# A change to a kernel

A Trainium2 kernel in raw Bass. Each change is traced through the code before it is run; then its result is given, and at the end why.

## The inputs

From the reference program:

~~~python
D_MODEL = 1024
BATCH = 1
SEQ = 2048
DEPTH = 1
HEAD_DIM = 64
ROPE_THETA = 10000.0
RMS_EPS = 1e-6
NEG_INF = -1e30
DIL_PAIRS = ((128, 1), (512, 4), (2048, 16))
DIL_HEADS = 4
DIL_TOTAL_HEADS = len(DIL_PAIRS) * DIL_HEADS
DIL_W = DIL_TOTAL_HEADS * HEAD_DIM
DIL_BLOCK = 64
SWA_Q_HEADS = 8
SWA_KV_HEADS = 2
SWA_WINDOW = 128
SWA_BLOCK = 128
SWA_QW = SWA_Q_HEADS * HEAD_DIM
SWA_KVW = SWA_KV_HEADS * HEAD_DIM
N_BRANCHES = 2
IN_SPLITS = tuple(int(v) for v in np.cumsum([DIL_W, DIL_W, DIL_W, SWA_QW, SWA_KVW, SWA_KVW, D_MODEL]))
IN_WIDTH = 3 * DIL_W + SWA_QW + 2 * SWA_KVW + N_BRANCHES * D_MODEL
MOE_GROUPS = 4
EXPERTS_PER_GROUP = 8
N_EXPERTS = MOE_GROUPS * EXPERTS_PER_GROUP
TOP_K = 2
D_EXPERT = 512
MOE_BLOCK = 128
N_MOD = 6
kernel_name = 'hybrid_dilated_swa_hmoe_adaln_encoder'
_drawn_inputs = setup_inputs
def setup_inputs(seed: int = 0) -> dict:
    key = jax.random.key(seed)
    ks = jax.random.split(key, 20)
    f32 = jnp.float32
    nrm = lambda k, shape, fan: jax.random.normal(k, shape, f32) * (fan ** -0.5)
    L, D = DEPTH, D_MODEL
    return {
        'x': jax.random.normal(ks[0], (BATCH, SEQ, D), f32),
        'c': jax.random.normal(ks[1], (BATCH, D), f32),
        'positions': jnp.broadcast_to(jnp.arange(SEQ, dtype=jnp.int32), (BATCH, SEQ)),
        'w_ada': nrm(ks[2], (L, D, N_MOD * D), D),
        'b_ada': 0.02 * jax.random.normal(ks[3], (L, N_MOD * D), f32),
        'g_mix': 1.0 + 0.05 * jax.random.normal(ks[4], (L, D), f32),
        'w_in': nrm(ks[5], (L, D, IN_WIDTH), D),
        'sink_logits': jax.random.normal(ks[6], (L, SWA_Q_HEADS), f32),
        'w_branch_a': nrm(ks[7], (L, DIL_HEADS * HEAD_DIM, D), DIL_HEADS * HEAD_DIM),
        'w_branch_b': nrm(ks[8], (L, SWA_QW, D), SWA_QW),
        'w_out': nrm(ks[9], (L, D, D), D),
        'g_ffn': 1.0 + 0.05 * jax.random.normal(ks[10], (L, D), f32),
        'w_group': nrm(ks[11], (L, D, MOE_GROUPS), D),
        'b_group': 0.01 * jax.random.normal(ks[12], (L, MOE_GROUPS), f32),
        'w_route': nrm(ks[13], (L, D, N_EXPERTS), D),
        'b_route': 0.01 * jax.random.normal(ks[14], (L, N_EXPERTS), f32),
        'w_expert_gate': nrm(ks[15], (L, N_EXPERTS, D, D_EXPERT), D),
        'w_expert_up': nrm(ks[16], (L, N_EXPERTS, D, D_EXPERT), D),
        'w_expert_down': nrm(ks[17], (L, N_EXPERTS, D_EXPERT, D), D_EXPERT),
        'g_final': 1.0 + 0.05 * jax.random.normal(ks[18], (D,), f32),
    }
def setup_inputs(seed=0):
    import zlib
    import numpy as np
    out = dict(_drawn_inputs(seed))
    spreads = {}
    factors = {'sink_logits': 8.0, 'b_group': 3.189, 'b_route': 3.824}
    for name, (base, spread) in spreads.items():
        noise = np.random.default_rng([zlib.crc32(name.encode()), seed]).standard_normal(out[name].shape)
        drawn = base * np.exp(spread * noise) if base else spread * noise
        out[name] = __import__('jax').numpy.asarray(drawn.astype(out[name].dtype))
    for name, factor in factors.items():
        out[name] = (out[name] * factor).astype(out[name].dtype)
    return out
~~~

## The kernel

This version passes the check below. Parts that the changes do not touch are left out, as marked.

~~~python
import numpy as np
import concourse.bass as bass
from concourse import mybir
from contextlib import ExitStack
F32 = mybir.dt.float32
F32R = mybir.dt.float32r
BF16 = mybir.dt.bfloat16
F16 = mybir.dt.float16
I32 = mybir.dt.int32
ALU = mybir.AluOpType
ACT = mybir.ActivationFunctionType
AX = mybir.AxisListType
# ... lines 13 to 64 left out
        self.eng, self.sem, self.n = eng, sem, 0
# ... lines 66 to 82 left out
def body(nc, A, out, ctx, debug):
# ... lines 84 to 292 left out
    def sem(name):
        if name not in sems:
            sems[name] = ctx.enter_context(nc.semaphore(name))
        return sems[name]
# ... lines 297 to 353 left out
    def pair_loop(eng, pair):
        with eng.Fori(0, TT // 4 - 1) as i:
            for c in range(2):
                pair(i, c, True)
        for c in range(2):
            pair(TT // 4 - 1, c, c == 0)
# ... lines 360 to 366 left out
    def _(sp):
# ... lines 368 to 455 left out
        with sp.Fori(0, TT // 4 - 1) as i:
            for c in range(2):
                pair = 2 * i + c
                sp.wait_ge(sem("oa_ready"), pair + 1)
                dilated_in(pair + 2, c)
                sp.wait_ge(sem("oT_done"), 2 * pair + 3)
                windowed_in(pair + 2, c)
                merge_out(pair, c)
# ... lines 464 to 469 left out
        def chunk(q, cc, more):
# ... lines 471 to 474 left out
            if more:
# ... lines 476 to 568 left out
        def last_round(q, more):
            for r in range(ROUND):
                t = ROUND * q + r
                if more:
# ... lines 573 to 704 left out
    def _(act):
# ... lines 706 to 723 left out
        def scale_row(t):
            act.wait_ge(sem("rstd"), t // ROUND + 1)
            wait(act, sem("xT_done"), t - 1)
            nc.scalar.activation(xn[t % 2][:], x_round[t // ROUND % 2][:, t % ROUND, :], ACT.Copy, scale=rstd1[:, t % ROUND:t % ROUND + 1]).then_inc(sem("xn_ready"), 1)
        squares(0)
        act.wait_ge(sem("reduced"), 2)
        nc.scalar.activation(sin_t[:], ang[:], ACT.Sin).then_inc(sem("angles_ready"), 1)
        nc.scalar.activation(cos_t[:], turn[:], ACT.Sin).then_inc(sem("angles_ready"), 1)
        for j in range(TT // 2):
            scale_row(2 * j)
            scale_row(2 * j + 1)
            for n in (2 * j, 2 * j + 1):
                raise_piece(n, n % 2)
            if j % 2 == 1 and (j + 1) // 2 < ROUNDS:
                squares((j + 1) // 2)
        act.wait_ge(sem("h_all"), TT)
        act.wait_ge(sem("rows_out"), 16 * (MOD_CHUNKS - NORM_FROM))
        raise_tile(0, 0, 0)
        act.wait_ge(sem("attn_consts"), 1)
        def take_projection(T, c, g):
            act.wait_ge(sem("proj_done"), T + 1)
            wait(act, sem("rot_done"), T)
            t = tile_of(T)
            src = bank[c]
            nq = 256 if g < 3 else 320
            nc.scalar.activation(qk_raw[:, 0:nq], src[:, 0:nq], ACT.Copy)
            if g < 3:
                nc.scalar.activation(v_dil[HD:P, ds(t, 1), :], src[0:HD, 256:384].rearrange("p (a m) -> p a m", a=1), ACT.Copy)
                last = nc.scalar.activation(v_dil[0:HD, ds(t + 1, 1), :], src[HD:P, 256:384].rearrange("p (a m) -> p a m", a=1), ACT.Copy)
            else:
                last = nc.scalar.activation(v_swa[:, ds(t + 1, 1), :], src[:, 320:384].rearrange("p (a m) -> p a m", a=1), ACT.Copy)
            last.then_inc(sem("proj_evicted"), 1)
        def step(T, c, gs, loads):
            if gs[0] is not None:
                raise_tile(T + 1, 1 - c, gs[0])
            if loads and not (isinstance(T, int) and T + TT >= PASSES * TT):
                raise_piece(T + TT, c)
            g2, g3 = gs[3], gs[4]
            def probs_T(u):
                n = unit(g3, T - 3, u)
                act.wait_ge(sem("eT_done"), n + 1)
                w = 256 if g3 < 3 else 384
                src = E_ps[:, 0, :] if g3 < 3 else E_ps[:, :, 0:384]
                if g3 < 3:
                    src = src.rearrange("p (h w) -> p h w", h=2)
                nc.scalar.activation(eT[:, :, 0:w], src, ACT.Copy).then_inc(sem("eT_ready"), 1)
            def exponentials(u):
                n = unit(g2, T - 2, u)
                act.wait_ge(sem("max_ready"), n + 1)
                w = 256 if g2 < 3 else 384
                row = o_row[c][u]
                for h in range(2):
                    last = nc.scalar.activation(e_sb[u][:, h, 0:w], e_sb[u][:, h, 0:w], ACT.Exp, bias=row[:, h, HD:HD + 1],
                                                scale=SCALE, accum_out=row[:, h, HD + 1:HD + 2])
                if g2 == 3:
                    last = nc.scalar.activation(esk[c][u][:], snk[c][u][:], ACT.Exp)
                last.then_inc(sem("exp_done"), 1)
            if g3 is not None:
                probs_T(0)
            if g3 == 3:
                probs_T(1)
            if gs[1] is not None:
                take_projection(T, c, gs[1])
            if g2 is not None:
                for u in units(g2):
                    exponentials(u)
        schedule(act, step)
        def raise_gate(n, c):
            act.wait_ge(sem("gates_done"), n + 1)
            for j in range(2):
                act.wait_ge(sem(f"g_in{j}"), 16 * (n + 1))
                cols = slice(j * (GATE_COLS // 2), (j + 1) * (GATE_COLS // 2))
                nc.scalar.activation(g_hi[c][:, cols], g_raw[j][:], ACT.Copy).then_inc(sem("g_hi_ready"), 1)
        def raise_chunk(q, k, cc):
            nc.scalar.activation(x_hi[cc][:, ds(k, 1), :], hT[:, ds(k, 1), ds(q * CHUNK, CHUNK)], ACT.Copy).then_inc(sem("x_hi_ready"), 1)
        act.wait_ge(sem("o_done"), SWA_T0 + 2 * TILES_PER_GROUP)
        raise_gate(0, 0)
        act.sem_inc(sem("oT_ready"), 2)
        def weights(pair, c):
            act.wait_ge(sem("wg_in"), pair + 1)
            nc.scalar.activation(wg[c][:], wg[c][:], ACT.Exp).then_inc(sem("wg_exp"), 1)
        def merge_pair(i, c, more):
            pair = 2 * i + c
            if more:
                weights(pair + 1, 1 - c)
            raise_chunk(0, pair, 0)
            act.wait_ge(sem(f"oT_out{c}"), 16 * (i + 1))
            for u in range(2):
                act.wait_ge(sem("oT_done"), 2 * pair + u + 2)
                cols = slice(u * P, (u + 1) * P)
                nc.scalar.activation(oT[c][:, 0:2, cols], PS[2 * u][:, 0:2 * P].rearrange("p (k s) -> p k s", k=2), ACT.Copy)
                nc.scalar.activation(oT[c][:, 2:OUT_K, cols], PS[2 * u + 1][:, 0:4 * P].rearrange("p (k s) -> p k s", k=4), ACT.Copy).then_inc(sem("oT_ready"), 1)
        weights(0, 0)
        pair_loop(act, merge_pair)
        def gate_chunk(q, cc, more):
            act.wait_ge(sem("o_in"), 16 * (q + 1))
            nc.scalar.activation(o_hi[cc][:], o_in[cc][:], ACT.Copy).then_inc(sem("o_hi_ready"), 1)
            with act.Fori(0, KD // 2) as i:
                for c in range(2):
                    n = KD * q + 2 * i + c
                    raise_gate(n + 1, 1 - c)
                    act.wait_ge(sem("gates_done"), n + 3)
                    for j in range(2):
                        last = nc.scalar.activation(sig[:, j, :], PS[4 * c + j][:], ACT.Sigmoid)
                    last.then_inc(sem("sig_ready"), 1)
                    if more:
                        raise_chunk(q + 1, 2 * i + c, 1 - cc)
                    act.wait_ge(sem("merged"), n + 1)
                    act.dma_start(mT_d[:, ds(2 * i + c, 1), ds(q * CHUNK, CHUNK)], mg[c][:].rearrange("p (a s) -> p a s", a=1)).then_inc(sem(f"mT_out{c}"), 16)
        for c in range(2):
            act.sem_inc(sem(f"mT_out{c}"), 16)
        chunk_loops(act, gate_chunk)
        def high_out(k):
            act.wait_ge(sem(f"slot_in{k % 4}"), 16 * (MOD_LOADS + k // 4 + 1))
            nc.scalar.activation(wo_hi[:, k, :], wo_raw[k % 4][:], ACT.Copy).then_inc(sem("wo_hi_ready"), 1)
        high_out(0)
        def high_tile(t, c, i):
            act.wait_ge(sem(f"m_in{c}"), 16 * (i + 1))
            wait(act, sem("y_done"), t - 1)
            nc.scalar.activation(m_hi[c][:], m_in[c][:], ACT.Copy).then_inc(sem("m_hi_ready"), 1)
        def norm_tile(t, c):
            act.wait_ge(sem("x1_ready"), t + 1)
            nc.scalar.activation(sq2[:], x1[c][:], ACT.Square, accum_out=st2[:, 0:1]).then_inc(sem("sumsq"), 1)
            act.wait_ge(sem("meansq"), ROUNDS + t + 1)
            nc.scalar.activation(st2[:, 2:3], st2[:, 1:2], ACT.Sqrt).then_inc(sem("rms"), 1)
        def evict_tile(t):
            act.wait_ge(sem("h2T_done"), t + 1)
            for j in range(2):
                last = nc.scalar.activation(h2T[:, 4 * j:4 * j + 4, :], PS[4 + j][:].rearrange("p (k s) -> p k s", k=4), ACT.Copy)
            last.then_inc(sem("h2T_ready"), 1)
        high_tile(0, 0, 0)
        for k in range(1, KD):
            high_out(k)
        high_tile(1, 1, 0)
        norm_tile(0, 0)
        high_tile(2, 0, 1)
        evict_tile(0)
        norm_tile(1, 1)
        def out_pair(i, more):
            for c in range(2):
                t = 2 * i + c
                if c == 0 or more:
                    high_tile(t + 1, 1 - c, i + c)
                evict_tile(t - 1)
                norm_tile(t, c)
        with act.Fori(1, TT // 2 - 1) as i:
            out_pair(i, True)
        out_pair(TT // 2 - 1, False)
        evict_tile(TT - 1)
        for n, t in enumerate((gex, ratio)):
            act.wait_ge(sem("differences"), n + 1)
            nc.scalar.activation(t[:], t[:], ACT.Exp).then_inc(sem("exponentials"), 1)
        def gate_up_high(e, k, slot, count):
            act.wait_ge(sem(f"ring_in{slot}"), count)
            nc.scalar.activation(gu[:, ds(gu_row(e, 0, k), 1), :], w_in[slot][:].rearrange("p (a n) -> p a n", a=1), ACT.Copy).then_inc(sem("gu_hi_ready"), 1)
        def next_expert_high(g, e):
            wait(act, sem("gu_done"), g)
            for j in range(KD):
                gate_up_high(e + 1, j, j % RING, ring_count(e, j))
        def down_high(g, e, extra=0):
            wait(act, sem("down_done"), g)
            for k in range(KE):
                slot = (KD + k) % RING
                act.wait_ge(sem(f"ring_in{slot}"), ring_count(e, KD + k) - extra)
                nc.scalar.activation(dn_hi[:, k, :], w_in[slot][:], ACT.Copy).then_inc(sem("dn_hi_ready"), 1)
        def rows_T(g):
            act.wait_ge(sem("xgT_done"), g + 1)
            if not isinstance(g, int) or g > 0:
                act.wait_ge(sem("gu_done"), g)
# ... lines 893 to 943 left out
        def last_round(q, more):
            for r in range(ROUND):
                if r < ROUND - 1:
                    weigh(q, r + 1)
                elif more:
# ... lines 949 to 963 left out
    def _(dve):
# ... lines 965 to 1036 left out
            nc.vector.tensor_tensor(tmp4[:, :, HALF:HD], r4[:, :, 0:HALF], sin_b, ALU.mult).then_inc(sem("rot_parts"), 1)
            dve.wait_ge(sem("rot_parts"), S + 1)
            nc.vector.tensor_tensor(qk_rot[:, 0:nh * HD], qk_rot[:, 0:nh * HD], qk_tmp[:, 0:nh * HD], ALU.add).then_inc(sem("rot_done"), 1)
        def step(T, c, gs, loads):
            g1, g2, g3 = gs[2], gs[3], gs[4]
            if g1 is not None:
                S = T - 1
                if g1 < 3:
                    rotary(S, g1)
                dve.wait_ge(sem("qkT_done"), S + 1)
                t = tile_of(S)
                q = qst[1 - c]
                tb = bank[2]
                for pair in range(1 if g1 < 3 else 2):
                    nc.vector.tensor_copy(q[0:HD, 2 * pair, :], tb[0:HD, pair * P:(pair + 1) * P])
                    nc.vector.tensor_copy(q[HD:P, 2 * pair + 1, :], tb[HD:P, pair * P:(pair + 1) * P])
                if g1 < 3:
                    last = nc.vector.tensor_copy(kT_dil[:, ds(HD + t * P, P)], tb[:, P:2 * P])
                else:
                    nc.vector.tensor_copy(kT_swa[0:HD, ds(P + t * P, P)], tb[0:HD, 2 * P:3 * P])
                    last = nc.vector.tensor_copy(kT_swa[HD:P, ds(P + t * P, P)], tb[0:HD, 2 * P:3 * P])
                last.then_inc(sem("qk_ready"), 1)
            for u in (0, 1):
                if g2 is not None and u in units(g2):
                    S = T - 2
                    n = unit(g2, S, u)
                    dve.wait_ge(sem("s_done"), n + 1)
                    w = 256 if g2 < 3 else 384
                    e = e_sb[u][:, :, 0:w]
                    if g2 < 3:
                        src = S_ps[:, 0, :].rearrange("p (h w) -> p h w", h=2)
                        mk = mask_dil
                    else:
                        src, mk = S_ps[:, :, 0:384], mask_swa
                    m = mk[:, ds(mask_index(g2, tile_of(S)), 1), :].broadcast_to([P, 2, w])
                    nc.vector.tensor_tensor(e, src, m, ALU.add).then_inc(sem("masked"), 1)
                    if g2 == 3 and u == 1 and gs[1] is not None:
                        rotary(T, 3)
                    dve.wait_ge(sem("masked"), n + 1)
                    wait(dve, sem("max_ready"), n)
                    nc.vector.tensor_reduce(mx[:], e, AX.X, ALU.max).then_inc(sem("maxed"), 1)
                    dve.wait_ge(sem("maxed"), n + 1)
                    wait(dve, sem(f"o_out{c}{u}"), 8 * (S - c) if u == 0 else 8 * (S - c) - 8 * SWA_T0)
                    negm = o_row[c][u][:, :, HD:HD + 1].rearrange("p h a -> p (h a)")
                    if g2 < 3:
                        nc.vector.tensor_scalar(negm, mx[:], -SCALE, None, ALU.mult).then_inc(sem("max_ready"), 1)
                    else:
                        head = ((S // TT) % 2) * 4 + 2 * u
                        nc.vector.scalar_tensor_tensor(negm, mx[:], -SCALE, nsink[:, ds(head, 2)], ALU.mult, ALU.min).then_inc(sem("nm_step"), 1)
                        dve.wait_ge(sem("nm_step"), n - SWA_T0 + 1)
                        nc.vector.tensor_tensor(snk[c][u][:], negm, sink_bc[:, ds(head, 2)], ALU.add).then_inc(sem("max_ready"), 1)
                if g3 is not None and u in units(g3):
                    S = T - 3
                    n = unit(g3, S, u)
                    row = o_row[1 - c][u]
                    dve.wait_ge(sem("pv_done"), n + 1)
                    src = O_ps[:, 0:P].rearrange("p (h m) -> p h m", h=2)
                    if g3 < 3:
                        nc.vector.tensor_copy(row[:, :, 0:HD], src).then_inc(sem("o_done"), 1)
                    else:
                        den = row[:, :, HD + 1:HD + 2].rearrange("p h a -> p (h a)")
                        nc.vector.tensor_tensor(rden[:], den, esk[1 - c][u][:], ALU.add).then_inc(sem("den_step"), 1)
                        dve.wait_ge(sem("den_step"), 2 * (n - SWA_T0) + 1)
                        nc.vector.reciprocal(rden[:], rden[:]).then_inc(sem("den_step"), 1)
                        dve.wait_ge(sem("den_step"), 2 * (n - SWA_T0) + 2)
                        rb = rden[:].rearrange("p (h a) -> p h a", a=1).broadcast_to([P, 2, HD])
                        nc.vector.tensor_tensor(row[:, :, 0:HD], src, rb, ALU.mult).then_inc(sem("o_done"), 1)
            if gs[1] == 3 and g2 != 3:
                rotary(T, 3)
        schedule(dve, step)
        def lower_chunk(q, k, cc):
            dve.wait_ge(sem("x_hi_ready"), KD * q + k + 1)
            at = (slice(None), ds(k, 1), ds(q * CHUNK, CHUNK))
            nc.vector.tensor_tensor(hT_lo[at], hT[at], x_hi[cc][:, ds(k, 1), :].bitcast(F32), ALU.subtract).then_inc(sem("x_lo_ready"), 1)
        def merge_link(ins, n):
            ins.then_inc(sem("merge_step"), 1)
            dve.wait_ge(sem("merge_step"), n)
        def views(c):
            rows = od[c][:].rearrange("p u g (h m) -> p u g h m", m=STAT)
            negm = rows[:, :, :, :, HD:HD + 1].rearrange("p u g h a -> p u g (h a)")
# ... lines 1117 to 1123 stand in the diff
            merge_link(nc.vector.tensor_tensor(nmin[:], nmin[:], negm[:, :, 2, :], ALU.min), n + 2)
            nc.vector.tensor_tensor(wg[c][:], per_h(nmin), negm, ALU.subtract).then_inc(sem("wg_in"), 1)
# ... lines 1126 to 1135 stand in the diff
            merge_link(nc.vector.tensor_tensor(wden[:], wg[c][:], den, ALU.mult), n + 1)
            merge_link(nc.vector.tensor_reduce(dsum[:], wden[:].rearrange("p u g h -> p u h g"), AX.X, ALU.add), n + 2)
            merge_link(nc.vector.reciprocal(dsum[:], dsum[:]), n + 3)
            merge_link(nc.vector.tensor_tensor(wg[c][:], wg[c][:], per_h(dsum), ALU.mult), n + 4)
            flat_wg = wg[c][:].rearrange("p u g (h a) -> p (u g h) a", a=1).broadcast_to([P, 2 * 3 * DIL_HEADS, HD])
            merge_link(nc.vector.tensor_tensor(wsum[:].rearrange("p u g (h m) -> p (u g h) m", m=HD), rows.rearrange("p u g h m -> p (u g h) m")[:, :, 0:HD], flat_wg, ALU.mult), n + 5)
# ... lines 1142 to 1148 stand in the diff
            dve.wait_ge(sem("o_hi_ready"), q + 1)
            nc.vector.tensor_tensor(o_lo[cc][:], o_in[cc][:], o_hi[cc][:].bitcast(F32), ALU.subtract).then_inc(sem("o_lo_ready"), 1)
            with dve.Fori(0, KD // 2) as i:
                for c in range(2):
                    n = KD * q + 2 * i + c
                    dve.wait_ge(sem("sig_ready"), n + 1)
                    dve.wait_ge(sem(f"mT_out{c}"), 16 * ((KD // 2) * q + i + 1))
                    nc.vector.tensor_tensor(sig[:, 0, :], sig[:, 0, :], PS[4 * c + 2][:], ALU.mult)
                    nc.vector.tensor_tensor(sig[:, 1, :], sig[:, 1, :], PS[4 * c + 3][:], ALU.mult).then_inc(sem("gated"), 1)
                    dve.wait_ge(sem("gated"), n + 3)
                    nc.vector.tensor_tensor(mg[c][:], sig[:, 0, :], sig[:, 1, :], ALU.add).then_inc(sem("merged"), 1)
                    if more:
                        lower_chunk(q + 1, 2 * i + c, 1 - cc)
        chunk_loops(dve, gate_chunk)
        for k in range(KD):
            dve.wait_ge(sem("wo_hi_ready"), k + 1)
            nc.vector.tensor_tensor(wo_lo[:, k, :], wo_raw[k % 4][:], wo_hi[:, k, :].bitcast(F32), ALU.subtract).then_inc(sem("wo_lo_ready"), 1)
        dve.wait_ge(sem("rows_in"), 64)
        def residual(t, c, i):
            dve.wait_ge(sem("y_done"), t + 1)
            wait(dve, sem(f"x1_out{c}"), 32 * i)
            for j in range(2):
                last = nc.vector.tensor_tensor(x1[c][:, j * 512:(j + 1) * 512], PS[2 * c + j][:], gt1b[:, j * 512:(j + 1) * 512], ALU.mult)
            last.then_inc(sem("y_evicted"), 1)
            dve.wait_ge(sem("y_evicted"), t + 1)
            dve.wait_ge(sem(f"x_in{c}"), 16 * (ROUNDS // 2 + i + 1))
            nc.vector.tensor_tensor(x1[c][:], x1[c][:], x_in[c][:], ALU.add).then_inc(sem("x1_ready"), 1)
            dve.wait_ge(sem("sumsq"), 1 * TT + t + 1)
            nc.vector.tensor_scalar(st2[:, 1:2], st2[:, 0:1], 1.0 / D, EPS, ALU.mult, ALU.add).then_inc(sem("meansq"), 1)
            dve.wait_ge(sem("rms"), ROUNDS + t + 1)
            nc.vector.reciprocal(st2[:, 3:4], st2[:, 2:3]).then_inc(sem("rstd"), 1)
            dve.wait_ge(sem("rstd"), ROUNDS + t + 1)
            nc.vector.scalar_tensor_tensor(h2[c][:], x1[c][:], st2[:, 3:4], A2b[:], ALU.mult, ALU.mult).then_inc(sem("h2_scaled"), 1)
            dve.wait_ge(sem("h2_scaled"), t + 1)
            nc.vector.tensor_tensor(h2[c][:], h2[c][:], B2b[:], ALU.add).then_inc(sem("h2_ready"), 1)
        def take_logits(t):
            dve.wait_ge(sem("logits_done"), t + 1)
            nc.vector.tensor_copy(logits[:, ds(t, 1), :], PS[6][:, 0:GROUPS + E].rearrange("p (a n) -> p a n", a=1)).then_inc(sem("logits_ready"), 1)
        residual(0, 0, 0)
        residual(1, 1, 0)
        with dve.Fori(1, TT // 2) as i:
            for c in range(2):
                take_logits(2 * i + c - 2)
                residual(2 * i + c, c, i)
        take_logits(TT - 2)
        take_logits(TT - 1)
        dve.wait_ge(sem("rows_in"), 80)
        dve.wait_ge(sem("route_consts"), 1)
        dve.wait_ge(sem("dve_chain"), ch.n)
        rb = r_bias[:].rearrange("p (a n) -> p a n", a=1).broadcast_to([P, TT, GROUPS + E])
        link(nc.vector.tensor_tensor(logits[:], logits[:], rb, ALU.add))
        gl = logits[:, :, 0:GROUPS]
        def wide(ap, n):
            return ap[:].broadcast_to([P, TT, n])
        def first_best(vals, n, best, eq, idx, oh_out):
            link(nc.vector.tensor_reduce(best[:].rearrange("p t a -> p (t a)"), vals, AX.X, ALU.max))
            link(nc.vector.tensor_tensor(eq[:], vals, wide(best, n), ALU.is_equal))
            link(nc.vector.scalar_tensor_tensor(eq[:], eq[:], -float(n), iota_e[:, :, 0:n], ALU.mult, ALU.add))
            link(nc.vector.tensor_reduce(idx[:].rearrange("p t a -> p (t a)"), eq[:], AX.X, ALU.min))
            link(nc.vector.tensor_tensor(oh_out[:], eq[:], wide(idx, n), ALU.is_equal))
        first_best(gl, GROUPS, gmax, geq, gidx, gsel)
        nc.vector.tensor_tensor(gex[:], gl, wide(gmax, GROUPS), ALU.subtract).then_inc(sem("differences"), 1)
        link(nc.vector.tensor_scalar(gsel[:], gsel[:], -NEG, NEG, ALU.mult, ALU.add))
        pen = gsel[:].rearrange("p t (g a) -> p (t g) a", a=1).broadcast_to([P, TT * GROUPS, PER_GROUP])
        link(nc.vector.tensor_copy(el[:], logits[:, :, GROUPS:]))
        el3 = el[:].rearrange("p t (g a) -> p (t g) a", a=PER_GROUP)
        link(nc.vector.tensor_tensor(el3, el3, pen, ALU.add))
        first_best(el[:], E, top[0], eeq, eidx, oh[0])
        link(nc.vector.scalar_tensor_tensor(el[:], oh[0][:], 2 * NEG, el[:], ALU.mult, ALU.add))
        first_best(el[:], E, top[1], eeq, eidx, oh[1])
        nc.vector.tensor_tensor(ratio[:], top[1][:], top[0][:], ALU.subtract).then_inc(sem("differences"), 1)
        nc.vector.tensor_tensor(both[:], oh[0][:], oh[1][:], ALU.add).then_inc(sem("both_ready"), 1)
        dve.wait_ge(sem("exponentials"), 1)
        link(nc.vector.tensor_reduce(gsum[:].rearrange("p t a -> p (t a)"), gex[:], AX.X, ALU.add))
        dve.wait_ge(sem("exponentials"), 2)
        link(nc.vector.tensor_scalar(rinv[:], ratio[:], 1.0, None, ALU.add))
        link(nc.vector.tensor_tensor(rinv[:], rinv[:], gsum[:], ALU.mult))
        link(nc.vector.reciprocal(pair_w[:, :, 0:1], rinv[:]))
        link(nc.vector.tensor_tensor(pair_w[:, :, 1:2], pair_w[:, :, 0:1], ratio[:], ALU.mult))
        dve.wait_ge(sem("ranks_done"), 1)
# ... lines 1229 to 1356 left out
    def _(pe):
# ... lines 1358 to 1463 left out
        with pe.Fori(0, TT // 4) as i:
            for c in range(2):
                for u in range(2):
                    pair = 2 * i + c
                    pe.wait_ge(sem("oa_ready"), pair + 1)
                    pe.wait_ge(sem("oT_ready"), 2 * pair + u + 1)
# ... lines 1470 to 1476 left out
        def gate_chunk(q, cc, more):
# ... lines 1478 to 1636 left out
~~~

## The check

Each version is built for the chip and then run in the instruction-level simulator with its race detector on. The run must end, and the outputs must be finite and agree with the reference within bounds. A version can fail by a data race, a semaphore race, a deadlock, NaN or inf, wrong values, a read of memory that it has not written, or a refusal by the build. The simulator fills memory that was never written with NaN and refuses most reads of bytes that still belong to an earlier tile.

## Change 1, to the kernel above

~~~diff
--- before.py
+++ after.py
@@ -1117,7 +1117,7 @@
             den = rows[:, :, :, :, HD + 1:HD + 2].rearrange("p u g h a -> p u g (h a)")
             return rows, negm, den
         per_h = lambda t3: t3[:].rearrange("p u (a h) -> p u a h", a=1).broadcast_to([P, 2, 3, DIL_HEADS])
-        def exponents(pair, i, c, n):
+        def exponents(i, c, n):
             _, negm, _ = views(c)
             dve.wait_ge(sem(f"od_in{c}"), 48 * (i + 1))
             merge_link(nc.vector.tensor_tensor(nmin[:], negm[:, :, 0, :], negm[:, :, 1, :], ALU.min), n + 1)
@@ -1126,10 +1126,7 @@
         def merge_pair(i, c, more):
             pair = 2 * i + c
             n = 8 * pair + 2
-            dve.wait_ge(sem("wg_in"), pair + 1)
-            if more:
-                exponents(pair + 1, i + c, 1 - c, n)
-                n = n + 2
+            exponents(i, c, n - 2)
             lower_chunk(0, pair, 0)
             rows, _, den = views(c)
             dve.wait_ge(sem("wg_exp"), pair + 1)
@@ -1142,7 +1139,6 @@
             merge_link(nc.vector.tensor_tensor(wsum[:, :, 0, :], wsum[:, :, 0, :], wsum[:, :, 1, :], ALU.add), n + 6)
             dve.wait_ge(sem("oT_done"), 2 * pair + 1)
             nc.vector.tensor_tensor(oa[:], wsum[:, :, 0, :], wsum[:, :, 2, :], ALU.add).then_inc(sem("oa_ready"), 1)
-        exponents(0, 0, 0, 0)
         pair_loop(dve, merge_pair)
         dve.sem_inc(sem("gated"), 2)
         def gate_chunk(q, cc, more):
~~~

### Trace

1. The diff, in order.
 - Hunk 1: `exponents` loses its unused argument `pair`. It touches `nmin`, `wg[c]`, `od[c]`, and the semaphores `od_in{c}`, `merge_step` and `wg_in`.
 - Hunk 2: `merge_pair` on the Vector engine loses `dve.wait_ge(sem("wg_in"), pair + 1)` and the look-ahead call for `pair + 1`, `1 - c`. It gains `exponents(i, c, n - 2)` for its own pair.
 - Hunk 3: the opening call `exponents(0, 0, 0, 0)` before `pair_loop` goes.

2. Does the `merge_step` count still fit? TT is 16, so `pair_loop` runs 3 trips of two and then two more, which is pairs 0 to 7.
 - Before: the opening call gives 1, 2. Pair 0 has n = 2, look-ahead links 3, 4, then n = 4 and links 5 to 10. The last pair has n = 58 and links 59 to 64.
 - After, pair 0: `exponents` with n - 2 = 0 links 1, 2, then n = 2 links 3 to 8.
 - After, pair 3: n = 26, exponents links 25, 26, then 27 to 32.
 - After, pair 7: n = 58, links 57, 58, then 59 to 64.
 Every wait value equals the number of increments issued, and the final total stays 64.

3. Do the index arguments pick the right input? `od_in{c}` is awaited at 48 * (i + 1). Pair 2i + c uses buffer c for the (i+1)th time, so pair 0 needs `od_in0` at 48, pair 1 needs `od_in1` at 48, pair 7 (i = 3) needs `od_in1` at 192. The old look-ahead used i + c with 1 - c and reached the same values. The data read is the data of the pair.

4. Does removing the `wg_in` wait expose `wg[c]` or `nmin`? The new `exponents` writes `wg[c]`, whose previous Vector use was two pairs ago and is followed by the `merge_link` waits. The previous pair's reads of `nmin` come before its `wg_in` increment, and `wait_ge(sem("wg_exp"), pair + 1)` in that pair proves that ScalarE had seen that increment. The reads are therefore complete before `nmin` is rewritten. ScalarE's in-place Exp on `wg[c]` is ordered by `wg_in` before it and `wg_exp` after it. No race opens here.

5. Who else depended on the look-ahead? ScalarE runs `weights(0, 0)` and then `pair_loop(act, merge_pair)`. Its body is, in order: `if more: weights(pair + 1, 1 - c)`, then `raise_chunk(0, pair, 0)`. `weights` begins with `act.wait_ge(sem("wg_in"), pair + 1)`, so called with pair + 1 it waits for `wg_in` at pair + 2. `raise_chunk` is what increments `x_hi_ready`.
 The Vector body after the change is: `exponents(i, c, n - 2)`, which increments `wg_in`, then `lower_chunk(0, pair, 0)`, which waits for `x_hi_ready` at `KD * q + k + 1` = pair + 1.

6. By hand, pair 0.
 - Vector: `exponents(0, 0, 0)` brings `wg_in` to 1. `lower_chunk(0, 0, 0)` waits for `x_hi_ready` at 1.
 - ScalarE: `weights(0, 0)` sees `wg_in` at 1 and issues the Exp, `wg_exp` becomes 1. `merge_pair(0, 0, True)` calls `weights(1, 1)`, which waits for `wg_in` at 2.
 - `wg_in` reaches 2 only in the Vector engine's pair 1, behind the `lower_chunk` of pair 0. `x_hi_ready` reaches 1 only through `raise_chunk(0, 0, 0)`, behind ScalarE's wait for 2.
 Both queues issue in order (the Trainium skill's PSUM page calls ScalarE and VectorE queues strict FIFO), so neither wait can be passed over.

7. Could another increment break the cycle? For `x_hi_ready`, chunk 0 gets exactly KD = 8 increments from the 8 pairs, and the waits in `lower_chunk` are KD * q + k + 1, leaving no surplus. For `wg_in`, the old waits at pair + 1 used one increment per pair. Some lines of other engines are left out, but an extra increment would have let ScalarE read `wg` too early in the old order. In the passing code the look-ahead ran before `lower_chunk`, so `wg_in` was 2 when ScalarE needed it.

8. Does the last pair matter? It has `more` false and would skip `weights`, but it is never reached.

9. Weighing: counts, indices and buffers close. The cycle between `wg_in` at 2 and `x_hi_ready` at 1 occurs at pair 0 on every schedule, before any output can be wrong. The forecast is a hang on the first merge pair.

Verdict before the run: it deadlocks (chance of passing: 2 in 100).

### Result

The version deadlocked.

~~~text
DeadlockException: Deadlock detected!
simulate(): machine quiescent with 7 timeline(s) still parked — deadlock:
  Core 0: ACT waits for DVE, DVE waits for ACT.
  The program has branches, so an instruction said to be still to come may never run.
  Core 0: ACT is stuck at I-3646 (Activation, kernel.py:804): wg_in (Sem200) is 1 and must be >= 2. DVE I-6488 (TensorTensor, kernel.py:1125) adds 1 on each pass of its loop, and DVE is stuck in that loop at I-12823; 3 more instructions would add to it.
  Core 0: DVE is stuck at I-12823 (FusedRegOps, just before kernel.py:1110): x_hi_ready (Sem202) is 0 and must be >= 1. ACT I-3659 (Activation, kernel.py:798) would add 1, but comes 2 instructions after I-3646, where ACT is stuck; 9 more instructions would add to it.
  Core 0: PL is stuck at I-2273 (TensorTensor, kernel.py:649): g_hi_ready (Sem172) is 2 and must be >= 3. ACT I-3751 (Activation, kernel.py:796) would add 1, but comes 47 instructions after I-3646, where ACT is stuck; 15 more instructions would add to it.
  Core 0: SP is stuck at I-12557 (FusedRegOps, just before kernel.py:446): oa_ready (Sem128) is 0 and must be >= 1. DVE I-6535 (TensorTensor, kernel.py:1141) would add 1, but comes 15 instructions after I-12823, where DVE is stuck; 3 more instructions would add to it.
  Core 0: PE is stuck at I-12998 (FusedRegOps, just before kernel.py:1467): oa_ready (Sem128) is 0 and must be >= 1. DVE I-6535 (TensorTensor, kernel.py:1141) would add 1, but comes 15 instructions after I-12823, where DVE is stuck; 3 more instructions would add to it.
~~~

## Trying a fix

Steps 5 and 6 found it. ACT I-3646 at line 804 is the Exp of `weights(1, 1)`, held at `wg_in` 1 of 2; DVE holds at `x_hi_ready` 0 of 1 in `lower_chunk(0, 0, 0)`. ScalarE must drop its look-ahead as well.

~~~diff
--- before.py
+++ after.py
@@ -805,6 +805,5 @@
         def merge_pair(i, c, more):
             pair = 2 * i + c
-            if more:
-                weights(pair + 1, 1 - c)
+            weights(pair, c)
             raise_chunk(0, pair, 0)
             act.wait_ge(sem(f"oT_out{c}"), 16 * (i + 1))
@@ -814,5 +813,4 @@
                 nc.scalar.activation(oT[c][:, 0:2, cols], PS[2 * u][:, 0:2 * P].rearrange("p (k s) -> p k s", k=2), ACT.Copy)
                 nc.scalar.activation(oT[c][:, 2:OUT_K, cols], PS[2 * u + 1][:, 0:4 * P].rearrange("p (k s) -> p k s", k=4), ACT.Copy).then_inc(sem("oT_ready"), 1)
-        weights(0, 0)
         pair_loop(act, merge_pair)
         def gate_chunk(q, cc, more):
~~~

ScalarE now waits for `wg_in` at pair + 1, which `exponents` supplies before `lower_chunk`, then reaches `raise_chunk`. Eight Exps run on the same buffers, so `wg_exp` still ends at 8. The next `wg_in` increment follows the Vector wait on `wg_exp`, which also orders the reuse of `nmin`. The remaining risk is a left-out line that relied on the look-ahead, or a race over `nmin` now that its direct wait is gone; both look small. Chance of passing: 91 in 100.

The patched version passed the check.

The run confirms that the cycle is gone and that the feared race over `nmin` does not show in the simulator; the patched version was not run on a chip. The patch cures the fault, keeps all of the change and gives up ScalarE's look-ahead Exp. "ScalarE must drop its look-ahead as well" is too strong: moving `raise_chunk(0, pair, 0)` above the `if more:` call would also break this cycle.

## Why change 1 failed

With in-order issue on two engines, neither may wait for the other's next-pair increment ahead of the increment that the other needs in the current pair, unless the other issues that next-pair increment before its own wait. Before the change the Vector engine's look-ahead stood in front of `lower_chunk` and protected ScalarE's order.

The rule comes from the code's wait values and the strict FIFO queues. The Trainium skill's page on hangs lists unsatisfiable semaphore waits as a cause, so a chip would hang too (not run).

The trace in hindsight. The forecast of a hang was right; steps 5 and 6 decided it, and the message confirms their values. Recounted, the `merge_step` values in step 2 hold: pair 0 takes 1 to 8, pair 3 takes 25 to 32, pair 7 takes 57 to 64.

Step 7 leaned partly on left-out lines, arguing that no unseen increment adds to `wg_in`; the message settles that doubt. The patched version keeps the Vector-engine change, and its pass in the simulator agrees with steps 2 to 4 on counts, indices and buffers.

To carry over. When a look-ahead is removed from one engine's loop, check the partner engine's loop for a wait on the next iteration's increment that stands before an increment the first engine needs in the current iteration.
